# A change to a kernel

A Trainium2 kernel in raw Bass. Each change is traced through the code before it is run; then its result is given, and at the end why.

## The inputs

From the reference program:

~~~python
D_MODEL = 1024
BATCH = 1
SEQ = 1024
DEPTH = 1
DEC_BATCH = 8
DEC_SEQ = 1
PAST_LEN = 512
PAGE_SIZE = 128
BR_WIDTH = 512
N_BRANCH = 4
DN_HEADS = 4
DN_DK = 128
DN_DV = 128
DN_QKV = 2 * DN_HEADS * DN_DK + DN_HEADS * DN_DV
DN_CHUNK = 64
CONV_W = 4
LRU_WIDTH = 512
LRU_BLOCKS = 8
LRU_BW = LRU_WIDTH // LRU_BLOCKS
LRU_C = 8.0
FOX_HEADS = 4
FOX_HD = 128
Q_BLOCK = 128
FOX_F_BIAS = 3.0
MEM_TOKENS = 256
MEM_HEADS = 4
MEM_HD = 128
EPS = 1e-6
F32 = jnp.float32
IN_SIZES = (
    DN_QKV, DN_HEADS * DN_DV, DN_HEADS, DN_HEADS,
    LRU_WIDTH, LRU_WIDTH,
    FOX_HEADS * FOX_HD, FOX_HEADS * FOX_HD, FOX_HEADS * FOX_HD, FOX_HEADS, FOX_HEADS * FOX_HD,
    MEM_HEADS * MEM_HD, MEM_HEADS * MEM_HD,
    N_BRANCH * D_MODEL)
IN_OFFSETS = tuple(int(o) for o in np.cumsum(IN_SIZES)[:-1])
N_IN = int(sum(IN_SIZES))
FOX_F_OFF = int(sum(IN_SIZES[:9]))
kernel_name = 'hybrid_gdn_rglru_fox_mem_step'
~~~

The reference program's inputs, by name, type and shape:

~~~text
x_prompt: float32 [1, 1024, 1024]
x_sample: float32 [8, 1, 1024]
cache_fox_k: float32 [1, 40, 128, 4, 128]
cache_fox_v: float32 [1, 40, 128, 4, 128]
cache_fox_logf: float32 [1, 40, 128, 4]
cache_mem_k: float32 [1, 8, 256, 4, 128]
cache_mem_v: float32 [1, 8, 256, 4, 128]
state_dn: float32 [1, 8, 4, 128, 128]
state_dn_conv: float32 [1, 8, 3, 1536]
state_lru_h: float32 [1, 8, 512]
state_lru_conv: float32 [1, 8, 3, 512]
page_table: int32 [8, 4]
mem_prompt: float32 [1, 256, 1024]
norm_w: float32 [1, 1024]
w_in: float32 [1, 1024, 10252]
b_in: float32 [1, 10252]
dn_conv_w: float32 [1, 4, 1536]
dn_A_log: float32 [1, 4]
dn_dt_bias: float32 [1, 4]
dn_onorm_w: float32 [1, 128]
lru_conv_w: float32 [1, 4, 512]
lru_conv_b: float32 [1, 512]
lru_w_r: float32 [1, 8, 64, 64]
lru_b_r: float32 [1, 512]
lru_w_i: float32 [1, 8, 64, 64]
lru_b_i: float32 [1, 512]
lru_lambda: float32 [1, 512]
fox_qn_w: float32 [1, 128]
fox_kn_w: float32 [1, 128]
mem_norm_w: float32 [1, 1024]
w_mem_kv: float32 [1, 1024, 1024]
mem_qn_w: float32 [1, 128]
mem_kn_w: float32 [1, 128]
w_branch: float32 [1, 4, 512, 1024]
w_out: float32 [1, 1024, 1024]
~~~

## The kernel

This version passes the check below. Parts that the changes do not touch are left out, as marked.

~~~python
from contextlib import ExitStack, contextmanager
import concourse.bass as bass
from concourse import mybir
F32 = mybir.dt.float32
F32R = mybir.dt.float32r
I32 = mybir.dt.int32
I8 = mybir.dt.int8
ALU = mybir.AluOpType
ACT = mybir.ActivationFunctionType
AX = mybir.AxisListType
P = 128
D = 1024
KD = D // P
SEQ = 1024
# ... lines 15 to 18 left out
H = 4
BW = 512
CONV = 4
CH = 128
SB16 = 16
NCH = SEQ // CH
# ... lines 25 to 63 left out
    def do(self, ins):
        self.step(ins)
        self.wait()
# ... lines 67 to 89 left out
class Kernel:
    def __init__(self, nc, ins, outs, ctx):
        self.nc, self.i, self.o, self.ctx = nc, ins, outs, ctx
        sb = lambda n, s, d=F32: ctx.enter_context(nc.sbuf_tensor(n, s, d))
# ... lines 94 to 97 left out
        self.ident = sb("ident", [P, P])
# ... lines 99 to 107 left out
        self.ps = ctx.enter_context(nc.psum_tensor("ps", [P, 8, 512], F32))
# ... lines 109 to 121 left out
        self.v_sem, self.v_n = sem("vector_step"), [0]
        self.a_sem, self.a_n = sem("scalar_step"), [0]
        self.p_sem, self.p_n = sem("pool_step"), [0]
# ... lines 125 to 203 left out
    def split_lo(self, pool, upto):
        for t in range(self.at_lo, min(upto, len(self.tiles))):
            nk = self.tiles[t][1]
            pool.wait_ge(self.w_hi, t + 1)
            pool.tensor_tensor(self.wL[:, t % 2, 0:nk], self.raw_at(t)[:, 0:nk],
                               self.wH[:, t % 2, 0:nk].bitcast(F32), ALU.subtract).then_inc(self.w_lo, 1)
            self.at_lo = t + 1
# ... lines 211 to 239 left out
        only = range(groups) if only is None else only
# ... lines 241 to 271 left out
def setup(K):
# ... lines 273 to 277 left out
    with ExitStack() as c:
        sb = lambda n, s, d=F32: c.enter_context(nc.sbuf_tensor(n, s, d))
        X = sb("x_rows", [P, TT8 + 1, D])
# ... lines 281 to 284 left out
        ST = sb("state_rows", [24, 1536])
# ... lines 286 to 296 left out
        rows = lambda ap: ap.rearrange("(r p) -> r p", p=P)
# ... lines 298 to 331 left out
        def _(pool):
            pool.memset(K.ident[:], 0.0).then_inc(made, 1)
# ... lines 334 to 478 left out
        K.left, K.first_tiles = left, two_tiles
class SmallColumns:
# ... lines 481 to 485 left out
        self.K = K
# ... lines 487 to 491 left out
        self.T, self.T1, self.U, self.S, self.S2, self.VT = (token(n) for n in (
            "s_z", "s_neg", "s_exp", "s_ratio", "s_square", "s_values"))
        self.FAC, self.PRE, self.EX = sb("s_factor", [P, M]), sb("s_before", [P, TT8, H]), sb("s_decode", [NB, M])
        self.TRI, self.ALL = sb("s_upto", [P, P]), sb("s_all", [P, P])
        self.ROWS = sb("s_rows", [TT8 * 3 * H, P])
# ... lines 497 to 501 left out
        self.rows = K.ps[0:TT8 * 3 * H, self.BANK, 384:384 + P]
# ... lines 503 to 529 left out
    def sync_stores(self, sp):
        K, VT, EX, rows_out = self.K, self.VT, self.EX, self.N["rows_out"]
        DNA, FF, DNB = self.DNA, self.FF, self.DNB
        sp.wait_ge(self.N["out"], 1)
        sp.dma_start(K.d_rows.rearrange("t x h p -> (t x h) p"), self.ROWS[:]).then_inc(rows_out, 16)
# ... lines 535 to 557 left out
    def act_values(self, act):
        N, DNB = self.N, self.DNB
        act.wait_ge(N["t1"], 1)
        act.activation(self.U[:], self.T1[:], ACT.Exp).then_inc(N["u"], 1)
# ... lines 562 to 564 left out
    def act_turned(self, act):
# ... lines 566 to 570 left out
        act.activation(self.ROWS[:], self.rows, ACT.Identity).then_inc(N["out"], 1)
# ... lines 572 to 600 left out
        K, N = self.K, self.N
# ... lines 602 to 608 left out
    def pe_turn(self, pe):
        K, N, M = self.K, self.N, self.M
# ... lines 611 to 613 left out
        pe.transpose(self.turned[0:NB, TT8], self.Z[:, SEQ:TOK], K.ident[0:2 * M, 0:2 * M]).then_inc(N["tr"], 1)
# ... lines 615 to 619 left out
    def pe_rows(self, pe):
        K, N = self.K, self.N
        pe.wait_ge(N["moved"], 1)
        pe.wait_ge(N["beta"], 1)
        pe.transpose(self.rows, K.TK[:].rearrange("p t x h -> p (t x h)"), K.ident[:]).then_inc(N["rowT"], 1)
# ... lines 625 to 638 left out
        self.K, self.src, self.SUM, self.bank = K, src, SUM, bank
# ... lines 640 to 659 left out
def conv_tiles(K, t0, n, name, states, par, silu, OUT, tag, tail, masks=None, squares=0, sums=None, small=False, side=None,
               first_tiles=None):
# ... lines 662 to 665 left out
    before, block = K.left, K.block
# ... lines 667 to 669 left out
        sb = lambda n_, s, d=F32: c.enter_context(nc.sbuf_tensor(tag + n_, s, d))
# ... lines 671 to 807 left out
        K.left = left
# ... lines 809 to 811 left out
        self.K, self.n, self.outs = K, n, (prompt_out, sample_out)
# ... lines 813 to 816 left out
        K = self.K
# ... lines 818 to 829 left out
        K = self.K
# ... lines 831 to 851 left out
def gate_branch(K, t0, name, G, tag, side=None, spill=None, fetch=None, fresh=False,
                next_by_dve=False, then=None):
    nc = K.nc
    before, block = K.left, K.block
    slot = (lambda j: j % 2) if spill is not None else (lambda j: j)
    with ExitStack() as c:
        sb = lambda n_, s, d=F32: c.enter_context(nc.sbuf_tensor(tag + n_, s, d))
# ... lines 859 to 955 left out
        K.left = left
class BranchIn:
    FIRST, COUNT = 0, H
    def __init__(self, K, tag, gate, SRC, LO, loaded=None):
        self.G, self.H = gate
# ... lines 961 to 984 left out
    def __init__(self, K, sb, t0, n, br, here, first=False, prepared=False, nxt=None, fetch=None,
                 late=None, begun=False, ahead=False):
        self.late, self.begun, self.ahead = late, begun, ahead
        self.K, self.t0, self.n, self.br, self.here = K, t0, n, br, here
        self.first, self.prepared, self.nxt, self.fetch = first, prepared, nxt, fetch
        self.before = K.left
# ... lines 991 to 1002 left out
        K = self.K
# ... lines 1004 to 1022 left out
        K, t0 = self.K, self.t0
# ... lines 1024 to 1043 left out
        K, NT, TH = self.K, self.NT, self.TH
# ... lines 1045 to 1074 left out
        K = self.K
# ... lines 1076 to 1115 left out
        K.left = left
def merge_and_output(K, t0, br, here):
# ... lines 1118 to 1120 left out
    K.y_out = [K.sem(f"y_out{q}") for q in range(NX)]
# ... lines 1122 to 1124 left out
    with ExitStack() as c:
        sb = lambda n_, s, d=F32: c.enter_context(nc.sbuf_tensor(n_, s, d))
# ... lines 1127 to 1135 left out
        ROWS = sb("o_decode_rows", [P, KD, 32 + NB], F32R)
        X = m.TH[:].rearrange("p s t -> p (s t)")[:, 0:NX * HALF].rearrange("p (s c) -> p s c", s=NX)
        x_in = [K.sem(f"ox_in{q}") for q in range(NX)]
        hi, lo, done, y = K.sem("m_hi"), K.sem("m_lo"), K.sem("o_done"), K.sem("y_ready")
        rows, clear = K.sem("o_rows"), K.sem("o_rows_clear")
        block = K.block
        if True:
# ... lines 1143 to 1173 left out
            def _(pool):
# ... lines 1175 to 1178 left out
                for e in range(4):
                    m.pool(pool, m.branch[2 * e] + 2)
                    weights(e)
                    if e == 0:
                        pool.memset(ROWS[:].bitcast(F32), 0.0).then_inc(clear, 1)
# ... lines 1184 to 1187 left out
            def _(act):
# ... lines 1189 to 1203 left out
                act.activation(ROWS[:, :, 0:NB], K.merged[:, :, SEQ:TOK], ACT.Identity, scale=0.5).then_inc(rows, 1)
# ... lines 1205 to 1207 left out
            def _(dve):
# ... lines 1209 to 1215 left out
                dve.wait_ge(rows, 1)
                dve.scalar_tensor_tensor(ROWS[:, :, 32:32 + NB], K.merged[:, :, SEQ:TOK], 0.5,
                                         ROWS[:, :, 0:NB].bitcast(F32), ALU.mult, ALU.subtract).then_inc(rows, 1)
# ... lines 1219 to 1228 left out
            def _(pe):
                def part(u, ks, begin, end):
                    e, t = units[u]
                    n = rows_of(t)
                    if t == TT8:
                        pe.wait_ge(rows, 2)
                        for k in ks:
                            for w in (WH, WL):
                                last = pe.matmul(K.ps[0:32 + NB, bank(u)], ROWS[:, k], w[e][:, k],
# ... lines 1238 to 1261 left out
class DeltaMasks:
# ... lines 1263 to 1271 left out
    def part(self, pool, x):
# ... lines 1273 to 1282 left out
        if x == 3:
            v = self.BLK[:].rearrange("p (b r) -> p b r", r=SB16)
            self.step(pool, pool.memset(self.BLK[:], 1.0))
            for base, mul in ((0, 1), (SB16 - 1, -1)):
                self.step(pool, pool.affine_select(out=v, in_=v, compare_op=ALU.is_ge, fill=0.0, base=base,
                                                   pattern=[[-SB16 * mul, P // SB16], [0, SB16]],
# ... lines 1289 to 1292 left out
        lower, s = x < 2, SB16 << x
# ... lines 1294 to 1302 left out
class UnitFactors(Side):
    N_SUMS = 2 * H * TT8
    def __init__(self, K, kept, c, sums):
# ... lines 1306 to 1308 left out
        self.K = K
        self.RN, self.GC = kept
        self.rows_in = K.sem("dn_rows_in")
        tmp = lambda n_, s: c.enter_context(nc.sbuf_tensor("u" + n_, s, F32))
        self.SS, self.TM, self.RB = tmp("_ss", [P, n]), tmp("_tm", [P, n]), tmp("_rows_in", [P, 2, H, TT8])
        self.ROWS = tmp("_rows", [n, P])
        self.DS, self.DR, self.DM = (tmp(x, [NB, 2, H]) for x in ("_d_ss", "_d_rn", "_d_tm"))
        self.N = {x: K.sem("unit_" + x) for x in ("read", "rn", "tr", "moved", "out", "d_tr", "d_sq", "d_rows")}
    def sync_part(self, sp, j):
        K, N = self.K, self.N
        if j == 0:
            sp.wait_ge(N["moved"], 1)
            sp.dma_start(K.d_unit.rearrange("x (t p) -> (x t) p", p=P), self.ROWS[:]).then_inc(N["out"], 16)
# ... lines 1322 to 1324 left out
    def load_rows(self, sp, ch):
        K, cols = self.K, slice(ch * CH, (ch + 1) * CH)
        for q, src in enumerate((K.d_rows[ch, 0], K.d_unit[0:H, cols], K.d_unit[H:2 * H, cols])):
            sp.dma_start(self.GC[:, q], src.unsqueeze(0).broadcast_to([P, H, CH])
# ... lines 1329 to 1333 left out
        K, N = self.K, self.N
# ... lines 1335 to 1345 left out
    def dve_part(self, dve, j):
        if j != 1:
            return
        K, N, R, DS, DR, DM = self.K, self.N, self.R, self.DS, self.DR, self.DM
# ... lines 1350 to 1352 left out
        v.do(dve.tensor_reduce(DS[:], R[:], AX.X, ALU.add))
# ... lines 1354 to 1359 left out
    def pe_part(self, pe, j, k):
        K, N = self.K, self.N
        if (j, k) == (1, 0):
            pe.wait_ge(N["rn"], 1)
            pe.transpose(K.ps[0:self.N_SUMS, 7, 0:P], self.RB[:].rearrange("p r h t -> p (r h t)"), K.ident[:]
                         ).then_inc(N["tr"], 1)
        if (j, k) == (1, 3):
            pe.wait_ge(N["moved"], 1)
            for r, x in enumerate((K.OT, K.merged)):
                for h in range(H):
                    last = pe.transpose(K.ps[0:NB, 7 - r, h * P:(h + 1) * P], x[:, h, SEQ:TOK], K.ident[:])
                last.then_inc(N["d_tr"], 1)
    def act_before(self, act, j):
        K, N = self.K, self.N
        if j == 1:
            act.wait_ge(N["tr"], 1)
            act.activation(self.ROWS[:], K.ps[0:self.N_SUMS, 7, 0:P], ACT.Identity).then_inc(N["moved"], 1)
# ... lines 1377 to 1379 left out
class DeltaOut:
    def __init__(self, K, sb):
        self.CUT = sb("d_cut", [P, H, SB16])
        self.NU, self.QKT = sb("d_nu", [P, 2, H, P]), sb("d_qkT", [P, 2, H, P])
        self.GATE, self.KN = sb("d_gate", [P, 2, TOK]), sb("d_kn", [P, H, P])
# ... lines 1385 to 1390 left out
class UnitsAndMemory(UnitFactors):
    def __init__(self, K, kept, c, tail, t_kv, sums):
        super().__init__(K, kept, c, sums)
        self.tail = tail
        tmp = lambda n_, s: c.enter_context(K.nc.sbuf_tensor("y" + n_, s, F32))
        self.GZ = tmp("_z_slots", [P, 2, TOK])
        self.X = tmp("_x", [P, 2, D])
# ... lines 1398 to 1435 left out
        K, Y = self.K, self.Y
# ... lines 1437 to 1450 left out
    def pe_part(self, pe, j, k):
# ... lines 1452 to 1462 left out
        for t in range(2):
            last = pe.transpose(self.K.ps[:, 6 + k % 2, t * P:(t + 1) * P], self.X[:, t, k * P:(k + 1) * P],
                                self.K.ident[:])
        last.then_inc(self.Y["tr"], 1)
def delta_rule(K, masks, units, out, t0, t_kv):
    nc = K.nc
    LV = 3
    SLOTS = 16
    NS = P // SB16
    LO, UP, NEGM, STR = masks.LO, masks.UP, masks.NEGM, masks.STR
    with ExitStack() as c:
        sb = lambda n_, s, d=F32: c.enter_context(nc.sbuf_tensor("d" + n_, s, d))
# ... lines 1475 to 1481 stand in the diff
        CUT = out.CUT
        YC, YT, I16 = sb("_y_block", [P, H, SB16]), sb("_y_term", [P, H, SB16]), sb("_eye_block", [P, SB16])
        ST, DT, W = (one(n_) for n_ in ("_state", "_dT", "_w"))
        RN, GC = units.RN, units.GC
        GATE, KN, spilled = out.GATE, out.KN, out.spilled
        SC, GE, GL = sb("_sc", [P, 3, NCH, H]), sb("_ge", [P, NCH, H]), sb("_g_end", [P, NCH, H])
# ... lines 1488 to 1490 left out
        qT = lambda ch: K.OT[:, :, ch * CH:(ch + 1) * CH]
        S = {n_: K.sem("dn_" + n_) for n_ in
             ("gl", "gld", "sc", "diff", "decay", "w", "unit", "qk", "qg", "gram", "nu", "tok", "kn", "vb",
              "kb", "turned", "block_out", "block_in", "solved", "cut", "m1", "m1e", "yT", "dxy", "upx", "upy", "ks", "rest", "u", "ue", "o", "ocp", "on",
              "oT", "oTe", "ds", "state", "zero", "fin", "fine", "stg")}
        B = [K.ps[:, b].rearrange("p (h d) -> p h d", h=H) for b in range(8)]
        BM, BX, BY = B[3], B[4], B[5]
        tokv = lambda ch, r: K.TK[:, ch, r]
        rk = lambda ch: RN[:, 1, :, ch]
        bc = lambda ap: ap.unsqueeze(2).broadcast_to([P, H, P])
# ... lines 1501 to 1509 stand in the diff
                for h in range(H):
                    q = kT(ch, h) if r == 0 else qT(ch)[:, h]
                    last = pe.matmul(B[6 + r][:, h], kT(ch, h), q, start=True, stop=True)
            last.then_inc(S["gram"], 1)
        def gram_values(dve, v, ch):
            dve.wait_ge(S["qk"], ch + 1)
            dve.wait_ge(S["gram"], ch + 1)
            v.step(dve.tensor_tensor(NU[:, ch % 2], B[6], W[:], ALU.mult))
            dve.tensor_tensor(QKT[:, ch % 2], B[7], DT[:], ALU.mult).then_inc(S["nu"], 1)
        def cut_blocks(dve, v, ch):
            dve.wait_ge(S["nu"], ch + 1)
            if ch:
                dve.wait_ge(S["block_out"], 16 * ch)
            v.do(dve.tensor_tensor(B[6], NU[:, ch % 2], mb(masks.BLK[:]), ALU.mult))
            dve.tensor_reduce(CUT[:], B[6].rearrange("p h (b i) -> p h i b", i=SB16), AX.X, ALU.add
                              ).then_inc(S["cut"], 1)
        class FirstChunk(Side):
# ... lines 1527 to 1530 left out
            def late_act(self, act, j):
                if j == 5:
                    act.wait_ge(S["diff"], 1)
                    act.activation(DT[:], DT[:], ACT.Exp).then_inc(S["decay"], 1)
                    act.activation(GC[:, 0], GC[:, 0], ACT.Exp).then_inc(S["unit"], 1)
            def late_dve(self, dve):
                early(dve)
                gram_values(dve, K.V(dve), 0)
                cut_blocks(dve, K.V(dve), 0)
# ... lines 1540 to 1544 left out
        before = K.left
        K.stores("dn")
        state_stored = K.stored
        if True:
            @block.sync
            def _(sp):
                def rows(ch):
                    sp.wait_ge(S["qg"], ch)
                    units.load_rows(sp, ch)
# ... lines 1554 to 1563 left out
                def load_blocks(ch):
                    sp.wait_ge(S["block_out"], 16 * (ch + 1))
                    if ch:
                        sp.wait_ge(S["solved"], ch)
                    else:
                        before(sp)
                    sp.dma_start(NB_[:].rearrange("p m h i -> p (m h i)"),
                                 K.d_blocks.rearrange("b m h i -> b (m h i)").unsqueeze(1).broadcast_to(
# ... lines 1572 to 1590 stand in the diff
                K.store(sp, K.o["dn_state"][0, 0].rearrange("h v k -> v h k"), KN[:])
                spill(END - 1)
                out.n = [len(range(t0 + q, END, 2)) for q in range(2)]
            @block.gpsimd
            def _(pool):
                g = K.G(pool)
                def decay(ch):
                    pool.wait_ge(units.rows_in, 48 * (ch + 1))
                    if ch >= 1:
                        pool.wait_ge(S["nu"], ch)
                    g.do(pool.tensor_tensor(DT[:], GC[:, 0], bc(tokv(ch, 0)), ALU.subtract))
                    pool.tensor_tensor(DT[:], DT[:], mb(NEGM[:]), ALU.add).then_inc(S["diff"], 1)
                    g.do(pool.tensor_tensor(W[:], GC[:, 2], mb(STR[:]), ALU.mult))
                def decayed_products(ch):
                    pool.wait_ge(S["decay"], ch + 1)
                    g.do(pool.tensor_tensor(DT[:], DT[:], bc(rk(ch)), ALU.mult))
                    pool.tensor_tensor(W[:], W[:], DT[:], ALU.mult).then_inc(S["w"], 1)
                    pool.wait_ge(S["w"], ch + 1)
                    pool.tensor_tensor(DT[:], DT[:], GC[:, 1], ALU.mult).then_inc(S["qk"], 1)
# ... lines 1610 to 1622 stand in the diff
                    for m in range(SB16 - 1):
                        n = SB16 - 1 - m
                        term = pool.tensor_tensor(YT[:, :, 0:n], NB_[:, m, :, m + 1:SB16],
                                                 YC[:, :, m:m + 1].broadcast_to([P, H, n]), ALU.mult)
                        if m == SB16 - 2:
                            term.then_inc(S["solved"], 1)
                            pool.wait_ge(S["solved"], ch + 1)
                        else:
                            g.do(term)
                        g.do(pool.tensor_tensor(YC[:, :, m + 1:SB16], YC[:, :, m + 1:SB16], YT[:, :, 0:n], ALU.add))
                def spread(ch):
                    if ch:
                        pool.wait_ge(S["u"], ch)
                    part = lambda x: x.rearrange("p (b i) -> p b i", i=SB16)
                    pool.tensor_tensor(Y[:].rearrange("p h (b i) -> p h b i", i=SB16),
                                      YC[:].unsqueeze(2).broadcast_to([P, H, NS, SB16]),
                                      part(masks.BLK[:]).unsqueeze(1).broadcast_to([P, H, NS, SB16]), ALU.mult
                                      ).then_inc(S["upy"], 1)
                early(pool)
                pool.memset(ST[:], 0.0).then_inc(S["zero"], 1)
                decay(0)
                decayed_products(0)
                pool.wait_ge(K.w_lo, t0)
# ... lines 1646 to 1670 stand in the diff
                a = K.A(act)
                def gate(t):
                    g = t - t0
                    act.wait_ge(K.tile_done, t + 1)
                    if g >= 2:
                        act.wait_ge(spilled[g % 2], 16 * (g // 2))
                    K.evac_by_bank(act, t, GATE[:, g % 2])
                def prepare_gram(ch):
                    act.wait_ge(S["diff"], ch + 1)
                    act.activation(DT[:], DT[:], ACT.Exp).then_inc(S["decay"], 1)
                    act.activation(GC[:, 0], GC[:, 0], ACT.Exp).then_inc(S["unit"], 1)
                def prepare_rows(ch):
                    act.wait_ge(S["tok"], ch + 1)
                    if ch >= 1:
                        act.wait_ge(S["kb"], ch)
                    act.activation(KN[:], B[6], ACT.Identity).then_inc(S["kn"], 1)
# ... lines 1687 to 1689 left out
                def output(ch):
                    act.wait_ge(S["oT"], ch + 1)
                    act.activation(qT(ch), B[7], ACT.Identity,
# ... lines 1693 to 1695 left out
                act.wait_ge(S["gl"], 1)
                act.activation(GL[:].rearrange("p c h -> p (c h)"), K.ps[:, 7, 0:NCH * H], ACT.Identity
                               ).then_inc(S["gld"], 1)
                act.wait_ge(S["gld"], 1)
                act.activation(GE[:], GL[:], ACT.Exp).then_inc(S["gld"], 1)
# ... lines 1701 to 1707 stand in the diff
                        if s in (0, 8):
                            gate(tile_of(ch, s) - 1)
                        if s in product_at(ch):
# ... lines 1711 to 1720 stand in the diff
                            act.wait_ge(S["u"], ch + 1)
                            act.activation(U[:], BX, ACT.Identity).then_inc(S["ue"], 1)
                        if s == 14:
# ... lines 1724 to 1729 stand in the diff
                act.wait_ge(S["fin"], 1)
                act.activation(KN[:], BY, ACT.Identity).then_inc(S["fine"], 1)
                gate(END - 1)
            @block.vector
            def _(dve):
                v = K.V(dve)
                def prepare_rows(ch):
                    dve.wait_ge(S["tok"], ch + 1)
                    dve.tensor_tensor(VB[:, ch % 2], B[7], bc(tokv(ch, 2)), ALU.mult).then_inc(S["vb"], 1)
                def first_x(ch):
                    dve.wait_ge(S["turned"], ch + 1)
                    dve.tensor_copy(X[:], BM).then_inc(S["upx"], 1)
                def level(ch, l):
# ... lines 1743 to 1745 left out
                    else:
                        dve.copy_predicated(Y[:], mb(UP[:, 0]), BY).then_inc(S["upy"], 1)
                def turned_x(ch, l):
                    dve.wait_ge(S["yT"], ch * (LV - 1) + l - 1)
                    dve.tensor_copy(Y[:], BY).then_inc(S["upy"], 1)
                def rest(ch):
                    dve.wait_ge(S["ks"], ch + 1)
                    dve.tensor_tensor(KS[:], BX, bc(SC[:, 0, ch]), ALU.mult).then_inc(S["rest"], 1)
                    dve.wait_ge(S["rest"], 2 * ch + 1)
                    dve.wait_ge(S["vb"], ch + 1)
                    dve.tensor_tensor(VB[:, ch % 2], VB[:, ch % 2], KS[:], ALU.subtract).then_inc(S["rest"], 1)
                def square_sums(ch):
                    dve.wait_ge(S["ocp"], ch + 1)
                    v.do(dve.tensor_reduce(OS[:], SQ[:], AX.X, ALU.add))
                def norm(ch):
                    v.do(dve.tensor_scalar(OS[:], OS[:], 1.0 / P, EPS, ALU.mult, ALU.add))
                    rsqrt(v, OS[:], OR[:], OM[:])
                    dve.tensor_tensor(O[:], O[:], bc(OR[:]), ALU.mult).then_inc(S["on"], 1)
                def decayed(ch):
                    if ch:
                        dve.wait_ge(S["state"], ch)
                    dve.tensor_tensor(STG[:], ST[:], bc(GE[:, ch]), ALU.mult).then_inc(S["stg"], 1)
                def state(ch):
                    dve.wait_ge(S["stg"], ch + 1)
# ... lines 1770 to 1776 stand in the diff
                v.do(dve.tensor_tensor(SC[:, 0], SC[:, 2], K.TK[:, :, 2], ALU.mult))
                rk_all = RN[:, 1].rearrange("p h t -> p t h")
# ... lines 1779 to 1804 stand in the diff
            @block.tensor
            def _(pe):
                def bulk(t, k):
                    K.project_step(pe, t, K.hH, K.hL, k)
                def gram(ch):
# ... lines 1810 to 1817 left out
                def rows(ch):
                    pe.wait_ge(S["nu"], ch + 1)
                    pe.wait_ge(S["cut"], ch + 1)
                    if ch == 0:
                        pe.wait_ge(S["gld"], 1)
                    for h in range(H):
                        pe.transpose(B[6][:, h], kT(ch, h), K.ident[:])
                    for h in range(H):
                        last = pe.transpose(B[7][:, h], vT(ch, h), K.ident[:])
                    last.then_inc(S["tok"], 1)
                def turn(ch):
# ... lines 1829 to 1831 left out
                    for h in range(H):
                        last = pe.transpose(BM[:, h], Y[:, h], K.ident[:])
                    last.then_inc(S["turned"], 1)
                def product(ch, l):
# ... lines 1836 to 1842 left out
                    for h in range(H):
                        last = pe.transpose(BY[:, h], X[:, h], K.ident[:])
                    last.then_inc(S["yT"], 1)
                def update(ch, l):
# ... lines 1847 to 1851 left out
                    for h in range(H):
                        if l < LV:
                            last = pe.matmul(BX[:, h], Y[:, h], M1[:, h], start=True, stop=True)
                        else:
                            last = pe.matmul(BY[:, h], M1[:, h], Y[:, h], start=True, stop=True)
                    last.then_inc(S["dxy"], 1)
                def output(ch):
                    pe.wait_ge(S["on"], ch + 1)
                    pe.wait_ge(S["vb"], min(ch + 3, NCH))
                    for h in range(H):
                        last = pe.transpose(B[7][:, h], O[:, h], K.ident[:])
                    last.then_inc(S["oT"], 1)
                def of_keys(ch):
                    pe.wait_ge(S["upx"], (ch + 1) * LV)
# ... lines 1866 to 1872 stand in the diff
                def values(ch):
                    pe.wait_ge(S["upy"], (ch + 1) * (LV + 1))
                    pe.wait_ge(S["rest"], 2 * ch + 2)
                    for h in range(H):
                        last = pe.matmul(BX[:, h], Y[:, h], VB[:, ch % 2, h], start=True, stop=True)
                    last.then_inc(S["u"], 1)
                    pe.wait_ge(S["qg"], ch + 1)
# ... lines 1880 to 1891 stand in the diff
                    last.then_inc(S["o"], 1)
                for k in range(8):
                    bulk(t0, k)
                    if k == 2:
                        pe.wait_ge(S["nu"], 1)
                        pe.matmul(K.ps[:, 7, 0:NCH * H].rearrange("p (c h) -> p c h", h=H), masks.SEL[:],
                                  K.TK[:, :, 0], start=True, stop=True).then_inc(S["gl"], 1)
                    if k == 4:
                        rows(0)
                for ch in range(NCH):
                    for s in range(SLOTS):
                        if s == 0 and ch + 1 < NCH:
                            gram(ch + 1)
                        if s == turn_at(ch):
                            turn(ch)
                        if s in product_at(ch):
# ... lines 1908 to 1914 stand in the diff
                        if s == 11:
                            of_keys(ch)
                        if s == 13:
                            values(ch)
                        if s == 14:
                            added(ch)
                        bulk(tile_of(ch, s), s % 8)
                for k in range(8):
                    bulk(END - 1, k)
                    if k == 3:
                        pe.wait_ge(S["state"], NCH)
                        for h in range(H):
                            last = pe.transpose(BY[:, h], ST[:, h], K.ident[:])
                        last.then_inc(S["fin"], 1)
                    if k == 4:
                        output(NCH - 1)
                pe.wait_ge(S["fine"], 1)
        def left(eng):
            eng.wait_ge(*K.emptied(END - 1))
            eng.wait_ge(S["on"], NCH)
            eng.wait_ge(S["fine"], 1)
        K.left = left
        out.state_stored = state_stored
class DeltaDecode(Side):
    POOL_AT = ((0,), (1, 2), (3, 4, 5), (6, 7))
    def __init__(self, K, kept, c):
        nc = K.nc
        self.K = K
        sb = lambda n_, s, d=F32: kept.enter_context(nc.sbuf_tensor("e" + n_, s, d))
        big = lambda n_, s: c.enter_context(nc.sbuf_tensor("e" + n_, s, F32))
# ... lines 1945 to 1973 left out
        K, N, SD, ADD, UU = self.K, self.N, self.SD, self.ADD, self.UU
# ... lines 1975 to 1986 left out
    def dve_part(self, dve, x):
        K, N, SK, UU, T, SD = self.K, self.N, self.SK, self.UU, self.T, self.SD
        v = K.V(dve)
        for b in range(NB // 2 * (x % 2), NB // 2 * (x % 2 + 1)):
            row = self.ROW[:, b]
            if x < 2:
# ... lines 1993 to 1996 left out
                v.do(dve.tensor_reduce(SK[:, b], T[:], AX.X, ALU.add))
# ... lines 1998 to 2000 left out
            else:
# ... lines 2002 to 2004 left out
                v.do(dve.tensor_reduce(self.O[:, b], T[:], AX.X, ALU.add))
# ... lines 2006 to 2010 left out
    def late_pe(self, pe, j, k):
        K, N = self.K, self.N
        if (j, k) == (1, 6):
            pe.wait_ge(N["o"], 1)
            pe.transpose(K.ps[0:32, 7, 0:P], self.O[:].rearrange("p b h -> p (b h)"), K.ident[:]
                         ).then_inc(N["oT"], 1)
        if (j, k) == (3, 7):
            pe.wait_ge(N["on"], 1)
            pe.transpose(K.ps[:, 7, 2 * P:2 * P + 32], self.OR[:], K.ident[0:32, 0:32]).then_inc(N["ob"], 1)
    def late_act(self, act, j):
        K, N = self.K, self.N
# ... lines 2022 to 2030 left out
        K, N = self.K, self.N
# ... lines 2032 to 2038 left out
class Lru(Side):
    def __init__(self, K, c, tail, kept):
        nc = K.nc
        self.K, self.tail = K, tail
        self.HS, self.HR = kept
        sb = lambda n_, s, d=F32: c.enter_context(nc.sbuf_tensor("l" + n_, s, d))
        self.BD = sb("_blocks", [P, 2, H, P])
        self.A, self.U = sb("_a", [P, H, TOK]), sb("_u", [P, H, TOK])
        self.SM = sb("_sp", [P, 6, H])
        self.h_stored = K.sem("lru_h_stored")
        self.N = {x: K.sem("lru_" + x) for x in ("zero", "w_in", "product", "gate", "nla", "a", "th", "u", "root",
                                                 "h", "hT", "hTe", "lam", "lamu")}
        self.lam = K.par[:, PROW["lru_lambda"]:PROW["lru_lambda"] + H]
    def conv_pool(self, pool):
        pool.memset(self.BD[:], 0.0).then_inc(self.N["zero"], 1)
    def conv_sync(self, sp):
        K = self.K
        sp.wait_ge(self.N["zero"], 1)
# ... lines 2057 to 2068 left out
        K = self.K
# ... lines 2070 to 2073 left out
        K, N = self.K, self.N
# ... lines 2075 to 2089 left out
    def late_pe(self, pe):
        K, N = self.K, self.N
        pe.wait_ge(N["h"], H)
        for t in range(H):
            last = pe.transpose(K.ps[0:9, 6, t * P:(t + 1) * P], self.HS[:, t], K.ident[:])
# ... lines 2095 to 2098 left out
    def act_before(self, act, j):
        K, N = self.K, self.N
        if j == H // 2:
            for t in range(H):
                act.wait_ge(N["u"], t + 1)
                act.activation(self.U[:, t], self.U[:, t], ACT.Sqrt).then_inc(N["root"], 1)
# ... lines 2105 to 2107 left out
        for x in range(12 * j, 12 * j + 12):
# ... lines 2109 to 2111 left out
            act.activation((self.A, self.U)[r][:, t, g * G3:(g + 1) * G3], K.ps[:, 6 + x % 2, 0:G3], ACT.Tanh,
                           scale=0.5, bias=K.hpar[:, b:b + 1]).then_inc(N["gate"], 1)
    def act_after(self, act, j):
# ... lines 2115 to 2117 left out
        for t in (2 * j, 2 * j + 1):
            act.wait_ge(N["nla"], t + 1)
            act.activation(self.U[:, t], self.A[:, t], ACT.Tanh).then_inc(N["th"], 1)
            act.activation(self.A[:, t], self.A[:, t], ACT.Exp, scale=-1.0).then_inc(N["a"], 1)
    def late_act(self, act):
        K, N = self.K, self.N
# ... lines 2124 to 2133 left out
    def dve_part(self, dve, j):
        K, N, A, U = self.K, self.N, self.A, self.U
        v = K.V(dve)
        if j < H // 2:
            for t in (2 * j, 2 * j + 1):
                dve.wait_ge(N["gate"], 6 * t + 6)
                v.step(dve.scalar_tensor_tensor(K.OT[:, t], U[:, t], 1.0, K.OT[:, t], ALU.add, ALU.mult))
                dve.tensor_scalar(A[:, t], A[:, t], 1.0, self.SM[:, 5, t:t + 1], ALU.add, ALU.mult
                                  ).then_inc(N["nla"], 1)
            for t in (2 * j, 2 * j + 1):
                dve.wait_ge(N["a"], t + 1)
                v.do(dve.tensor_tensor(self.A2[:], A[:, t], A[:, t], ALU.mult))
                dve.scalar_tensor_tensor(U[:, t], self.A2[:], 1.0, U[:, t], ALU.add, ALU.mult).then_inc(N["u"], 1)
                dve.wait_ge(N["u"], t + 1)
            return
        for t in range(2 * j - H, 2 * j - H + 2):
            dve.wait_ge(N["root"], t + 1)
            v.do(dve.scalar_tensor_tensor(U[:, t], U[:, t], 0.5, K.OT[:, t], ALU.mult, ALU.mult))
            v.step(dve.tensor_tensor_scan(K.OT[:, t, 0:SEQ], A[:, t, 0:SEQ], U[:, t, 0:SEQ], 0.0, ALU.mult, ALU.add))
            v.do(dve.tensor_tensor(A[:, t, SEQ:TOK], A[:, t, SEQ:TOK], K.convs[:, t, 24:32], ALU.mult))
            v.do(dve.tensor_tensor(K.OT[:, t, SEQ:TOK], A[:, t, SEQ:TOK], U[:, t, SEQ:TOK], ALU.add))
            dve.tensor_copy(self.HS[:, t], K.OT[:, t, SEQ - 1:TOK]).then_inc(N["h"], 1)
class RowTurns:
    BANK = 6
    def __init__(self, K, tag, at=None):
        self.K, self.tag, self.at = K, tag, at or {}
# ... lines 2160 to 2170 left out
    def pe(self, pe, turn):
        K = self.K
# ... lines 2173 to 2177 left out
        for h in range(H):
            if kind == "out":
                last = pe.transpose(K.ps[0:n, self.BANK, h * P:(h + 1) * P], src[:, h], K.ident[:])
            else:
                last = pe.transpose(K.ps[:, self.BANK, h * P:h * P + n], src[:, h], K.ident[0:n, 0:n])
        last.then_inc(self.turned, 1)
    def act(self, act, turn):
        K = self.K
# ... lines 2186 to 2192 left out
def project_tiles(K, t0, n, row, DST, tag, x=None, cols=TOK, turns=None, rows=None, stores=(), RQ=None,
# ... lines 2194 to 2200 left out
    before, block = K.left, K.block
    K.stores(tag)
    with ExitStack() as c:
        sb = lambda n_, s, d=F32: c.enter_context(nc.sbuf_tensor(tag + n_, s, d))
# ... lines 2205 to 2207 left out
        if rows is not None:
            row_list, sizes, norm, after = rows
            nt = len(sizes)
            T = sb("_t", [P, H, P])
            SS, RN, TM = (sb(x_, [P, nt, H]) for x_ in ("_ss", "_rn", "_tm"))
        flat = lambda x_: x_[:].rearrange("p a h -> p (a h)")
        if True:
# ... lines 2215 to 2240 left out
            def _(pool):
                if side:
                    for j in range(n):
                        if j < n - 1:
                            K.split_lo(pool, t0 + j + 2)
# ... lines 2246 to 2249 left out
                if not by_dve:
                    K.split_lo(pool, end + 1 if preload else end)
                if ahead:
                    K.split_lo(pool, end + 2)
# ... lines 2254 to 2345 left out
        def left(eng):
# ... lines 2347 to 2351 left out
            if rows is not None:
                eng.wait_ge(turns.normed, len(rows[0]))
# ... lines 2354 to 2361 left out
        K.left = left
# ... lines 2363 to 2366 left out
        self.K, self.t0, self.n, self.slots = K, t0, n, slots
# ... lines 2368 to 2370 left out
        K, j, q = self.K, t - self.t0, (t - self.t0) % self.slots
# ... lines 2372 to 2377 left out
        K, q = self.K, (t - self.t0) % self.slots
# ... lines 2379 to 2385 left out
        self.K, self.t0, self.name, self.G = K, t0, name, G
# ... lines 2387 to 2389 left out
        K, G, j = self.K, self.G, t - self.t0
# ... lines 2391 to 2405 left out
def attend(K, KT, V, RQ, Q, tag, fox, t0, nt, new_bulk, turned, branch=None):
# ... lines 2407 to 2416 left out
    W = SEQ if fox else MEM
# ... lines 2418 to 2436 left out
    with ExitStack() as c:
        sb = lambda n_, s, d=F32: c.enter_context(nc.sbuf_tensor(tag + n_, s, d))
# ... lines 2439 to 2474 left out
        before, block, last_norms = K.left, K.block, K.last_norms
        if True:
# ... lines 2477 to 2564 left out
            def _(pe):
# ... lines 2566 to 2594 left out
                def turn_back(n):
# ... lines 2596 to 2598 left out
                    pe.transpose(BO, OQ[:, n % 2], K.ident[:]).then_inc(N["b"], 1)
# ... lines 2600 to 2674 left out
            def _(dve):
                v = K.V(dve)
                before(dve)
                def logits(n):
# ... lines 2679 to 2696 left out
                    dve.tensor_reduce(NM[:, n % 4:n % 4 + 1], lg, AX.X, ALU.max, negate=True).then_inc(N["max"], 1)
# ... lines 2698 to 2710 left out
                def decode_keys(b):
# ... lines 2712 to 2718 left out
                    dve.tensor_reduce(SB[:, :, b], kv, AX.X, ALU.add).then_inc(M["sc"], 1)
# ... lines 2720 to 2729 left out
                def decode_max():
# ... lines 2731 to 2738 left out
                    else:
                        dve.wait_ge(M["q_out"], 16)
                        v.do(dve.tensor_copy(DL, BANK[0:R, 0:PW]))
                        dve.tensor_reduce(DM[:], DL, AX.X, ALU.max, negate=True).then_inc(M["max"], 1)
# ... lines 2743 to 2874 left out
        K.left = left
def build(nc, ins, outs):
    with ExitStack() as ctx:
        K = Kernel(nc, ins, outs, ctx)
        dram = lambda name, shape: nc.dram_tensor(name, shape, F32).ap()
        K.d_rows = dram("rows_g_c_beta", (TT8, 3, H, P))
        K.d_ab = dram("decode_alpha_beta_rows", (2, H, NB))
        K.d_lf = dram("decode_logf", (NB, H))
        K.d_qk = dram("decode_qk", (2, NB, H, P))
        K.d_unit = dram("unit_factors_q_k", (2 * H, SEQ))
        K.d_q = dram("decode_q", (NB, H, P))
        K.d_mkv = dram("mem_kv_spill", (2 * H, P, MEM))
        K.d_z = dram("z_gate_spill", (H, P, TOK))
        K.d_blocks = dram("delta_blocks", (P // SB16, SB16, H, SB16))
        K.d_gate = dram("gate_spill", (4, KD, P, TOK))
# ... lines 2890 to 2893 left out
        K.gate_of = {}
# ... lines 2895 to 2937 left out
        with K.joined():
# ... lines 2939 to 2964 left out
            with nc.sbuf_tensor("fox_k_new_rows", [NB, H, P], F32) as KS:
                KR = K.merged[:, 0:H].rearrange("p h t -> p (h t)")[:, 0:SEQ * H].rearrange(
# ... lines 2967 to 2973 left out
                project_tiles(K, at["fv"], 4, BROW["fv"], VX, "fv", turns=turns,
                              rows=(k_rows, sizes, K.knw, after), late=decode, ready=K.emptied(at["fv"] - 1), turned_first=True, ahead=True,
# ... lines 2976 to 3020 left out
        with K.joined():
            sb = in_stack(memory)
            KX, VX = KV[:, 0:H], KV[:, H:2 * H]
            KR, VR = sb("mem_k_rows", [P, 2, H, P]), sb("mem_v_rows", [P, 2, H, P])
# ... lines 3025 to 3033 left out
            project_tiles(K, at["mq"], 4, BROW["mq"], K.OT, "mq", turns=turns, RQ=RQ, begun=True,
                          rows=([KR[:, j] for j in range(2)], [P, P], K.mknw, after),
# ... lines 3036 to 3070 left out
~~~

## The check

Each version is built for the chip and then run in the instruction-level simulator with its race detector on. The run must end, and the outputs must be finite and agree with the reference within bounds. A version can fail by a data race, a semaphore race, a deadlock, NaN or inf, wrong values, a read of memory that it has not written, or a refusal by the build. The simulator fills memory that was never written with NaN and refuses most reads of bytes that still belong to an earlier tile.

## Change 1, to the kernel above

~~~diff
--- before.py
+++ after.py
@@ -1475,7 +1475,7 @@
         one = lambda n_: sb(n_, [P, H, P])
         two = lambda n_: sb(n_, [P, 2, H, P])
         X, Y, M1, U, STG, O, KS = (one(n_) for n_ in ("_x", "_y", "_m1", "_u", "_st_decayed", "_o", "_k_state"))
-        QG, VB, KD_ = (two(n_) for n_ in ("_qgT", "_vb", "_kdec"))
+        QG, VB, KD_ = sb("_qgT", [P, 3, H, P]), two("_vb"), one("_kdec")
         NU, QKT = out.NU, out.QKT
         SQ = M1
         NB_ = sb("_blocks", [P, SB16, H, SB16])
@@ -1501,9 +1501,11 @@
         mb = lambda ap: ap.unsqueeze(1).broadcast_to([P, H, P])
         tile_of = lambda ch, s: t0 + 1 + 2 * ch + s // 8
         END = t0 + 2 * NCH + 2
-        ROWS = 5
-        turn_at = lambda ch: 4 if ch == 0 else 1
-        product_at = lambda ch: {5: 1, 7: 2, 9: 3} if ch == 0 else {3: 1, 6: 2, 9: 3}
+        RUN_IN = 3
+        turn_at = lambda ch: 4 if ch < RUN_IN else 1
+        product_at = lambda ch: {5: 1, 7: 2, 9: 3} if ch < RUN_IN else {3: 1, 6: 2, 9: 3}
+        rows_at = lambda ch: (11, 6, 6)[ch] if ch < RUN_IN else 5
+        exp_at = lambda ch: (15, 11, 9)[ch] if ch < RUN_IN else 7
         early, block = K.left, K.block
         def gram_products(pe, ch):
             for r in range(2):
@@ -1572,19 +1574,20 @@
                                      [NS, SB16, H * SB16 * SB16])).then_inc(S["block_in"], 16)
                 store_blocks(0)
                 load_blocks(0)
+                rows(1)
                 K.loads(sp, t0 + 3)
-                rows(1)
                 for ch in range(NCH):
                     spill(tile_of(ch, 0) - 1)
                     K.loads(sp, tile_of(ch, 0) + 3)
+                    if ch < 2:
+                        rows(ch + 2)
                     if ch + 1 < NCH:
                         store_blocks(ch + 1)
-                    if ch + 2 < NCH:
-                        rows(ch + 2)
-                    if ch + 1 < NCH:
                         load_blocks(ch + 1)
                     spill(tile_of(ch, 0))
                     K.loads(sp, tile_of(ch, 8) + 3)
+                    if 1 <= ch < NCH - 3:
+                        rows(ch + 3)
                 spill(END - 2)
                 K.loads(sp, END + 2)
                 sp.wait_ge(S["fine"], 1)
@@ -1610,13 +1613,15 @@
                     pool.wait_ge(S["unit"], ch + 1)
                     g.do(pool.tensor_tensor(GC[:, 0], GC[:, 0], GC[:, 1], ALU.mult))
                 def decayed_queries(ch):
-                    if ch >= 2:
-                        pool.wait_ge(S["o"], ch - 1)
-                    pool.tensor_tensor(QG[:, ch % 2], qT(ch), GC[:, 0], ALU.mult).then_inc(S["qg"], 1)
+                    if ch >= 3:
+                        pool.wait_ge(S["o"], ch - 2)
+                    pool.tensor_tensor(QG[:, ch % 3], qT(ch), GC[:, 0], ALU.mult).then_inc(S["qg"], 1)
                 def prepare_rows(ch):
                     pool.wait_ge(S["kn"], ch + 1)
                     pool.wait_ge(S["sc"], 3)
-                    pool.tensor_tensor(KD_[:, ch % 2], KN[:], bc(SC[:, 1, ch]), ALU.mult).then_inc(S["kb"], 1)
+                    if ch:
+                        pool.wait_ge(S["ds"], ch)
+                    pool.tensor_tensor(KD_[:], KN[:], bc(SC[:, 1, ch]), ALU.mult).then_inc(S["kb"], 1)
                 def solve(ch):
                     pool.wait_ge(S["block_in"], 16 * (ch + 1))
                     g.do(pool.tensor_copy(YC[:], I16[:].unsqueeze(1).broadcast_to([P, H, SB16])))
@@ -1646,25 +1651,32 @@
                 K.split_lo(pool, t0 + 2)
                 before(pool)
                 decayed_queries(0)
-                decay(1)
-                decayed_products(1)
-                prepare_rows(0)
+                pool.wait_ge(S["zero"], 2)
                 solve(0)
                 spread(0)
+                decay(1)
+                prepare_rows(0)
+                decayed_products(1)
                 decayed_queries(1)
                 for ch in range(NCH):
-                    K.split_lo(pool, tile_of(ch, 0) + 2)
+                    if ch < RUN_IN:
+                        K.split_lo(pool, tile_of(ch, 0) + 2)
                     if ch + 2 < NCH:
                         decay(ch + 2)
+                    if ch >= RUN_IN:
+                        K.split_lo(pool, tile_of(ch, 0) + 2)
+                    if ch + 1 < NCH:
+                        solve(ch + 1)
+                    if ch < 2:
+                        spread(ch + 1)
+                    if ch + 2 < NCH:
                         decayed_products(ch + 2)
+                        decayed_queries(ch + 2)
+                    K.split_lo(pool, tile_of(ch, 8) + 2)
+                    if 2 <= ch < NCH - 1:
+                        spread(ch + 1)
                     if ch + 1 < NCH:
                         prepare_rows(ch + 1)
-                        solve(ch + 1)
-                    K.split_lo(pool, tile_of(ch, 8) + 2)
-                    if ch + 1 < NCH:
-                        spread(ch + 1)
-                    if ch + 2 < NCH:
-                        decayed_queries(ch + 2)
                 K.split_lo(pool, END + 1)
             @block.scalar
             def _(act):
@@ -1701,7 +1713,6 @@
                 a.step(act.activation(SC[:, 2], K.TK[:, :, 0], ACT.Exp))
                 act.wait_ge(S["sc"], 1)
                 act.activation(SC[:, 1], SC[:, 1], ACT.Exp).then_inc(S["gld"], 1)
-                prepare_gram(1)
                 prepare_rows(0)
                 for ch in range(NCH):
                     for s in range(SLOTS):
@@ -1711,10 +1722,10 @@
                             level(ch, product_at(ch)[s])
                         if s in (2, 10):
                             K.split_hi(act, tile_of(ch, s) + 2)
-                        if s == ROWS and ch + 1 < NCH:
+                        if s == rows_at(ch) and ch + 1 < NCH:
                             prepare_rows(ch + 1)
-                        if s == ROWS and ch + 2 < NCH:
-                            prepare_gram(ch + 2)
+                        if s == 6 and ch == 0:
+                            prepare_gram(1)
                         if s == 8 and ch:
                             output(ch - 1)
                         if s == 13:
@@ -1724,6 +1735,8 @@
                             act.wait_ge(S["o"], ch + 1)
                             act.activation(SQ[:], B[6], ACT.Square)
                             act.activation(O[:], B[6], ACT.Identity).then_inc(S["ocp"], 1)
+                        if s == exp_at(ch) and ch + 2 < NCH:
+                            prepare_gram(ch + 2)
                 gate(END - 2)
                 K.split_hi(act, END + 1)
                 output(NCH - 1)
@@ -1770,7 +1783,8 @@
                     dve.wait_ge(S["ds"], ch + 1)
                     dve.tensor_tensor(ST[:], STG[:], BY, ALU.add).then_inc(S["state"], 1)
                 before(dve)
-                v.do(dve.tensor_reduce(I16[:], K.ident[:].rearrange("p (b i) -> p i b", i=SB16), AX.X, ALU.add))
+                dve.tensor_reduce(I16[:], K.ident[:].rearrange("p (b i) -> p i b", i=SB16), AX.X, ALU.add
+                                  ).then_inc(S["zero"], 1)
                 dve.wait_ge(S["gld"], 2)
                 dve.tensor_tensor(SC[:, 1], GL[:], K.TK[:, :, 0], ALU.subtract).then_inc(S["sc"], 1)
                 dve.wait_ge(S["gld"], 3)
@@ -1779,26 +1793,35 @@
                 dve.tensor_tensor(SC[:, 0], SC[:, 0], rk_all, ALU.mult).then_inc(S["sc"], 1)
                 dve.tensor_tensor(SC[:, 1], SC[:, 1], rk_all, ALU.mult).then_inc(S["sc"], 1)
                 dve.wait_ge(S["sc"], 3)
-                dve.wait_ge(S["zero"], 1)
+                dve.wait_ge(S["zero"], 2)
                 prepare_rows(0)
                 for ch in range(NCH):
-                    if ch + 1 < NCH:
-                        gram_values(dve, v, ch + 1)
-                        cut_blocks(dve, v, ch + 1)
                     if ch:
                         square_sums(ch - 1)
+                    if 1 <= ch < NCH - 1:
+                        gram_values(dve, v, ch + 1)
+                    if ch == 2:
+                        cut_blocks(dve, v, ch + 1)
                     first_x(ch)
+                    if 1 <= ch < NCH - 1 and ch != 2:
+                        cut_blocks(dve, v, ch + 1)
                     if ch:
                         norm(ch - 1)
                     level(ch, 1)
-                    if ch + 1 < NCH:
+                    if 1 <= ch < NCH - 1:
                         prepare_rows(ch + 1)
                     turned_x(ch, 2)
                     level(ch, 2)
+                    if ch == 0:
+                        gram_values(dve, v, 1)
                     decayed(ch)
                     turned_x(ch, 3)
+                    if ch == 0:
+                        cut_blocks(dve, v, 1)
                     level(ch, 3)
                     rest(ch)
+                    if ch == 0:
+                        prepare_rows(1)
                     state(ch)
                 square_sums(NCH - 1)
                 norm(NCH - 1)
@@ -1866,7 +1889,7 @@
                     if ch:
                         pe.wait_ge(S["state"], ch)
                     else:
-                        pe.wait_ge(S["zero"], 1)
+                        pe.wait_ge(S["zero"], 2)
                     for h in range(H):
                         last = pe.matmul(BX[:, h], kT(ch, h), ST[:, h], start=True, stop=True)
                     last.then_inc(S["ks"], 1)
@@ -1880,12 +1903,12 @@
                     if ch + 1 < NCH:
                         pe.wait_ge(S["kn"], ch + 2)
                     for h in range(H):
-                        pe.matmul(B[6][:, h], QG[:, ch % 2, h], ST[:, h], start=(h == 0), stop=False)
+                        pe.matmul(B[6][:, h], QG[:, ch % 3, h], ST[:, h], start=(h == 0), stop=False)
                 def added(ch):
                     pe.wait_ge(S["ue"], ch + 1)
                     pe.wait_ge(S["kb"], ch + 1)
                     for h in range(H):
-                        last = pe.matmul(BY[:, h], KD_[:, ch % 2, h], U[:, h], start=True, stop=True)
+                        last = pe.matmul(BY[:, h], KD_[:, h], U[:, h], start=True, stop=True)
                     last.then_inc(S["ds"], 1)
                     for h in range(H):
                         last = pe.matmul(B[6][:, h], QKT[:, ch % 2, h], U[:, h], start=False, stop=(h == H - 1))
@@ -1908,7 +1931,7 @@
                             product(ch, product_at(ch)[s])
                         if s - 1 in product_at(ch):
                             update(ch, product_at(ch)[s - 1])
-                        if s == ROWS and ch + 1 < NCH:
+                        if s == rows_at(ch) and ch + 1 < NCH:
                             rows(ch + 1)
                         if s == 8 and ch:
                             output(ch - 1)
~~~

### Trace

1. The hunks in order.
   - Allocation: `QG` goes from two slots to three, and `KD_` from two to one.
   - Constants: `ROWS` gives way to `RUN_IN`, `rows_at` and `exp_at`. `turn_at` and `product_at` use the late form for chunks 0 to 2.
   - Sync queue: `rows(1)` goes before `K.loads(sp, t0 + 3)`, and `rows(ch+2)` becomes two placements.
   - Pool: `QG` uses `% 3` with wait `S["o"]`; `KD_` gains a wait on `S["ds"]`; `solve(0)` comes after `zero` 2; the loop is reordered.
   - Scalar: `prepare_gram(1)` moves to slot 6 of chunk 0, and later ones to `exp_at`.
   - Vector: `I16` increments `zero`; `gram_values`, `cut_blocks`, `prepare_rows` and `square_sums` move.
   - PE: `zero` 2, new indices, `rows_at`.

2. Space: `QG` gains one [P, H, P] and `KD_` loses one, so the net is 0 bytes.

3. `zero` now has two incrementers, the pool's `memset(ST)` and vector's `I16` reduce. Could a wait be met by the wrong one? The printed waits (pool, vector, `of_keys`) all ask for 2, which needs both. The pool reads `I16` in `solve(0)` only after that wait, replacing the cover that `sc` 3 gave. `decayed(0)` reads `ST` after vector's own wait for 2.

4. `QG`: chunk 3 writes slot 0 after `wait_ge(S["o"], ch - 2)` = 1, and `o` reaches 1 after chunk 0's last product. Chunk 7 writes slot 1 after `o` 5, when chunk 4 is done. Reads use `ch % 3` after `qg` ≥ ch+1.

5. `KD_`: the write for chunk ch waits `ds` ≥ ch, so `added(ch-1)` has read it. `added(ch)` waits `kb` ≥ ch+1. `KN` is rewritten only after `kb` ≥ ch.

6. `GC` loads: the trips give rows 1 (head), 2 (ch 0), 3 and 4 (ch 1, start and end), then 5, 6, 7 (ends of ch 2, 3, 4). Each appears once and in order, so `rows_in` 48*(ch+1) stays right. Each waits `qg` ≥ ch, after the last pool read of the earlier `GC`.

7. Head of the pool, is there a cycle? `solve(0)` needs `block_in` 16, and sync issues `load_blocks(0)` before `rows(1)`. `decay(1)` needs `rows_in` 96, whose load waits `qg` 1 (already given), and `nu` 1. `prepare_rows(0)` needs `kn` 1, issued by scalar before its loop. `decayed_products(1)` needs `decay` 2 from scalar at slot 6. Scalar's level at slot 5 needs `spread(0)`, already issued. `K.loads(sp, t0 + 3)` now follows `rows(1)`; `split_lo(t0 + 2)` precedes `qg` 1, so tile t0+1 must be loaded earlier. The loader's body is not printed, but the steady pattern loads two tiles ahead.

8. Chunk 0 on vector: `gram_values(1)` waits `qk` 2 (scalar slot 6) and `gram` 2 (PE slot 0). It sits after `level(0,2)`, whose update is at PE slot 8. `cut_blocks(1)` follows `turned_x(0,3)` (PE slot 9), and `block_out` 16 is already stored. PE `rows(1)` at slot 11 needs `nu` 2 and `cut` 2, both free of later PE work. `rest(0)` needs `ks` from the same slot; `prepare_rows(1)` needs `tok` 2; `state(0)` needs `ds` from slot 14. No loop forms.

9. Pool trip 0: `split_lo` to t0+3 serves the bulk from slot 8. `decay(2)` needs `rows_in` 144 and `nu` 2. `solve(1)` needs `cut` 2 through sync. `spread(1)` needs `u` 1 (PE slot 13). `decayed_products(2)` needs `decay` 3 (scalar slot 15, waiting only on `diff` 3). Then `split_lo` to t0+4 feeds tile t0+3 in chunk 1. `prepare_rows(1)` needs `kn` 2 (slot 11) and `ds` 1 (slot 14). It runs.

10. Pool trip 1: `split_lo` to t0+5 comes first and meets slot 8. `decay(3)` needs `rows(3)` with `qg` 3, from trip 0. `cut_blocks(2)` follows `first_x(1)`, needing `turn(1)` at slot 4 and `spread(1)`. Scalar's `prepare_rows(2)` at slot 6 needs `kb` 2, from the end of trip 0. `decay` 4 comes at slot 11. `spread(2)` needs `u` 2.

11. Trip 2 needs `rows(4)` with `qg` 4, given in trip 1, and `decay` 5 at slot 9; its second `split_lo` precedes `spread(3)`. Trip 3 puts `decay(5)` before `split_lo`: it needs `rows(5)` with `qg` 5 (trip 2) and `nu` 5, which vector reaches from PE slot 0. So w_lo for slot 8 does not wait on slot 8. `turn(3)` at slot 1 has `spread(3)` from trip 2. Trip 6 does `solve(7)`, `spread(7)`, `prepare_rows(7)`; trip 7 only splits. `spread` runs for 1, 2, then 3 to 7, once each.

12. `Y`: `spread(ch)` still waits `u` ≥ ch, so the last PE read is over, and `upy` keeps its order. Up to chunk 6, `YC` is rewritten only after later `g.do` waits have passed the preceding `spread`. `DT` and `W` are rewritten after `nu` ≥ ch, so vector's two products are finished.

13. `QKT` for chunk ch+1 reuses the slot of ch-1. `square_sums(ch-1)` now precedes it and waits `ocp` ≥ ch, after `o`; that is stricter than before.

14. Bank 7 is the sharp place. `prepare_rows(1)` on vector now follows `rest(0)`, so PE's `rest` 2 wait in `values(0)` no longer implies `vb` 2. `gram(2)` at slot 0 of chunk 1 overwrites bank 7. Its waits are left out. Yet `gram(1)` already needs a `vb` 1 wait there, as nothing printed between `rows(0)` and it covers vector's read, so a `vb` wait of some form must stand in those lines. Whether it counts with ch is not visible; it remains a risk. `output(ch)` separately waits `vb` ≥ min(ch+3, NCH). If it waits `vb` 2, vector supplies that from `tok` 2 with no cycle.

15. Bank 6: `cut_blocks` writes after its own `gram_values`, PE `rows` waits `cut`, and PE's query products wait `kn` ≥ ch+2. Bank 6 is handed over cleanly.

16. Spill chain: scalar's gate(t0+3), chunk 1 slot 8, needs spill(t0+1), which follows `load_blocks(1)` and `cut` 2. Sync's end-of-trip `rows(ch+3)` needs `qg` ch+3, reached after scalar slot 7 or 9 of that chunk, and later loads are not needed until the next chunk.

17. Weighing: no printed fault. The riskiest new access is vector's late read of bank 7 in chunk 0 against `gram(2)`, resting on an unprinted `vb` wait; the riskiest printed one is the single `KD_`, closed by `pool.wait_ge(S["ds"], ch)`. The forecast is a pass.

Verdict before the run: it passes the check (chance of passing: 80 in 100).

### Result

The version passed the check. It also gave the right result on a Trainium2 chip.

## Why change 1 passed

A near version failed with a data race:

~~~text
RaceCondition: Single-core race (core 0)
READ(d_eye_block) without proper synchronization with prior op WRITE(d_eye_block) which is DVE instruction #283, but this READ is only synchronized with DVE instructions through #282.
Prior Instruction I-4178 : DVE TensorReduce wait:S[dn_unit]>=1 out=[dt.float32@d_eye_block_set:[[16, 128], [1, 16]]] in=[dt.float32@ident_set:[[128, 128], [1, 16], [16, 8]]] op=AluOpType.add axis=AxisListType.X  update:S[vector_step]++1
Current Instruction I-3168 :  PL TensorCopy wait:S[dn_block_in]>=16 out=[dt.float32@d_y_block_set:[[64, 128], [1, 64]]] in=[dt.float32@d_eye_block_set:[[16, 128], [0, 4], [1, 16]]]  update:S[pool_step]++1
~~~

From that version to this one:

~~~diff
--- before.py
+++ after.py
@@ -1652,4 +1652,5 @@
                 before(pool)
                 decayed_queries(0)
+                pool.wait_ge(S["zero"], 2)
                 solve(0)
                 spread(0)
@@ -1783,5 +1784,6 @@
                     dve.tensor_tensor(ST[:], STG[:], BY, ALU.add).then_inc(S["state"], 1)
                 before(dve)
-                v.do(dve.tensor_reduce(I16[:], K.ident[:].rearrange("p (b i) -> p i b", i=SB16), AX.X, ALU.add))
+                dve.tensor_reduce(I16[:], K.ident[:].rearrange("p (b i) -> p i b", i=SB16), AX.X, ALU.add
+                                  ).then_inc(S["zero"], 1)
                 dve.wait_ge(S["gld"], 2)
                 dve.tensor_tensor(SC[:, 1], GL[:], K.TK[:, :, 0], ALU.subtract).then_inc(S["sc"], 1)
@@ -1792,7 +1794,9 @@
                 dve.tensor_tensor(SC[:, 1], SC[:, 1], rk_all, ALU.mult).then_inc(S["sc"], 1)
                 dve.wait_ge(S["sc"], 3)
-                dve.wait_ge(S["zero"], 1)
+                dve.wait_ge(S["zero"], 2)
                 prepare_rows(0)
                 for ch in range(NCH):
+                    if ch:
+                        square_sums(ch - 1)
                     if 1 <= ch < NCH - 1:
                         gram_values(dve, v, ch + 1)
@@ -1803,5 +1807,4 @@
                         cut_blocks(dve, v, ch + 1)
                     if ch:
-                        square_sums(ch - 1)
                         norm(ch - 1)
                     level(ch, 1)
@@ -1887,5 +1890,5 @@
                         pe.wait_ge(S["state"], ch)
                     else:
-                        pe.wait_ge(S["zero"], 1)
+                        pe.wait_ge(S["zero"], 2)
                     for h in range(H):
                         last = pe.matmul(BX[:, h], kT(ch, h), ST[:, h], start=True, stop=True)
~~~

The easiest place to break was the pool's first read of `I16`. Before the change, `prepare_rows(0)` ran ahead of `solve(0)`. Its `pool.wait_ge(S["sc"], 3)` could be met only after vector had passed the `v.do` on the `I16` reduce.

The change puts `solve(0)` first, so that cover is gone. In the near version the reduce updated only `vector_step`. The message pairs that DVE TensorReduce into `d_eye_block`, #283, with the pool's TensorCopy, whose only wait is `dn_block_in` and which is synchronised only through #282. That is `pool.tensor_copy(YC[:], I16[:]...)`.

Here the reduce ends in `.then_inc(S["zero"], 1)` and the pool has `pool.wait_ge(S["zero"], 2)` before `solve(0)`. The pool's `memset(ST)` gives the other increment, so only the full 2 proves both writes. The vector wait and the one in `of_keys` rise from 1 to 2 as well.

The deciding rule, that a cross-engine read needs a wait that can be met only after the write has completed, comes from the message and the code. The Trainium skill's overview (The Big Picture) agrees: engines synchronise only through semaphores.

The trace in hindsight. The forecast was right. Step 3 decided it: it names the lost `sc` 3 cover, the two incrementers of `zero`, and the wait for 2 that needs both.

Step 16 is false in "reached after scalar slot 7 or 9 of that chunk". For chunk 1, `rows(4)` waits for `qg` 4, which follows `decayed_products(3)` and `decay` 4, and `exp_at(1)` is 11. Slot 9 holds for chunk 2 and slot 7 for chunks 3 and 4. The no-cycle conclusion survives.

Steps 7 and 14 rested on left-out lines: the body of `K.loads`, and the waits in `gram`. The clean run settles both doubts for the checker: no deadlock at the head, and no race on bank 7. Step 17 ranked bank 7 and `KD_` above `I16`, the place where the near version failed.

To carry over. When a first read on one engine is moved ahead of another call on that engine, list the waits inside the call it passes and find which of them covered the read. If a second engine's increment is added to an existing semaphore, raise every wait that could be met by the wrong one, so that it needs both.
